# A change to a kernel

A Trainium2 kernel in raw Bass. Each change is traced through the code before it is run; then its result is given, and at the end why.

## The inputs

From the reference program:

~~~python
D_MODEL = 1024
BATCH = 1
SEQ = 256
DEPTH = 2
DEC_BATCH = 8
DEC_SEQ = 8
PAST_LEN = 1024
PAGE_SIZE = 128
N_MIXERS = 2
N_SWA_LAYERS = (DEPTH + 1) // 2
N_GLA_LAYERS = DEPTH // 2
SWA_HEAD_DIM = 64
SWA_HEADS = D_MODEL // SWA_HEAD_DIM
SWA_KV_HEADS = SWA_HEADS // 4
SWA_GROUP = SWA_HEADS // SWA_KV_HEADS
WINDOW = 128
SWA_BLOCK = 128
ROPE_THETA = 10000.0
GLA_HEADS = 4
GLA_KEY_DIM = D_MODEL // 2
GLA_VAL_DIM = D_MODEL
GLA_DK = GLA_KEY_DIM // GLA_HEADS
GLA_DV = GLA_VAL_DIM // GLA_HEADS
GLA_GATE_RANK = 16
GLA_GATE_NORMALIZER = 16.0
GLA_CHUNK = 64
N_EXPERTS = 64
TOP_K = 8
N_GROUPS = 8
TOPK_GROUPS = 4
EXPERT_FF = D_MODEL // 4
SHARED_FF = EXPERT_FF
ROUTED_SCALE = 2.5
MOE_BLOCK = 128
NORM_EPS = 1e-6
kernel_name = "hybrid_swa_gla_moe_adaln_step"
_drawn_inputs = setup_inputs
def setup_inputs(seed: int = 0) -> dict:
    key = jax.random.key(seed)
    ks = iter(jax.random.split(key, 40))
    f32 = jnp.float32
    def nrm(shape, scale):
        return jax.random.normal(next(ks), shape, f32) * scale
    D = D_MODEL
    qkv_w = (SWA_HEADS + 2 * SWA_KV_HEADS) * SWA_HEAD_DIM
    gla_in = 2 * GLA_KEY_DIM + 2 * GLA_VAL_DIM
    return {
        "x_prompt": nrm((BATCH, SEQ, D), 1.0),
        "x_sample": nrm((DEC_BATCH, DEC_SEQ, D), 1.0),
        "c_prompt": nrm((BATCH, D), 1.0),
        "c_sample": nrm((DEC_BATCH, D), 1.0),
        "cache_swa_k": nrm((N_SWA_LAYERS, DEC_BATCH, WINDOW, SWA_KV_HEADS, SWA_HEAD_DIM), 1.0),
        "cache_swa_v": nrm((N_SWA_LAYERS, DEC_BATCH, WINDOW, SWA_KV_HEADS, SWA_HEAD_DIM), 1.0),
        "state_gla": nrm((N_GLA_LAYERS, DEC_BATCH, GLA_HEADS, GLA_DK, GLA_DV), 0.5),
        "norm_mix_g": 1.0 + nrm((DEPTH, D), 0.05),
        "norm_ffn_g": 1.0 + nrm((DEPTH, D), 0.05),
        "final_g": 1.0 + nrm((D,), 0.05),
        "ada_w": nrm((DEPTH, D, 6 * D), 0.5 * D ** -0.5),
        "ada_b": nrm((DEPTH, 6 * D), 0.02),
        "swa_wqkv": nrm((N_SWA_LAYERS, D, qkv_w), D ** -0.5),
        "swa_sinks": nrm((N_SWA_LAYERS, SWA_HEADS), 0.5),
        "swa_wo": nrm((N_SWA_LAYERS, SWA_HEADS * SWA_HEAD_DIM, D), (SWA_HEADS * SWA_HEAD_DIM) ** -0.5),
        "gla_win": nrm((N_GLA_LAYERS, D, gla_in), D ** -0.5),
        "gla_wa1": nrm((N_GLA_LAYERS, D, GLA_GATE_RANK), D ** -0.5),
        "gla_wa2": nrm((N_GLA_LAYERS, GLA_GATE_RANK, GLA_KEY_DIM), GLA_GATE_RANK ** -0.5),
        "gla_ba": nrm((N_GLA_LAYERS, GLA_KEY_DIM), 0.1),
        "gla_norm_g": 1.0 + nrm((N_GLA_LAYERS, GLA_DV), 0.05),
        "gla_wo": nrm((N_GLA_LAYERS, GLA_VAL_DIM, D), GLA_VAL_DIM ** -0.5),
        "moe_router": nrm((DEPTH, D, N_EXPERTS), D ** -0.5),
        "moe_bias": nrm((DEPTH, N_EXPERTS), 0.01),
        "moe_wg": nrm((DEPTH, N_EXPERTS, D, EXPERT_FF), D ** -0.5),
        "moe_wu": nrm((DEPTH, N_EXPERTS, D, EXPERT_FF), D ** -0.5),
        "moe_wd": nrm((DEPTH, N_EXPERTS, EXPERT_FF, D), EXPERT_FF ** -0.5),
        "shared_wg": nrm((DEPTH, D, SHARED_FF), D ** -0.5),
        "shared_wu": nrm((DEPTH, D, SHARED_FF), D ** -0.5),
        "shared_wd": nrm((DEPTH, SHARED_FF, D), SHARED_FF ** -0.5),
    }
def setup_inputs(seed=0):
    import zlib
    import numpy as np
    out = dict(_drawn_inputs(seed))
    spreads = {}
    factors = {'swa_sinks': 7.515}
    for name, (base, spread) in spreads.items():
        noise = np.random.default_rng([zlib.crc32(name.encode()), seed]).standard_normal(out[name].shape)
        drawn = base * np.exp(spread * noise) if base else spread * noise
        out[name] = __import__('jax').numpy.asarray(drawn.astype(out[name].dtype))
    for name, factor in factors.items():
        out[name] = (out[name] * factor).astype(out[name].dtype)
    return out
~~~

## The kernel

This version passes the check below. Parts that the changes do not touch are left out, as marked.

~~~python
from contextlib import ExitStack
import concourse.bass as bass
import numpy as np
from concourse import mybir
F32 = mybir.dt.float32
F32R = mybir.dt.float32r
BF16 = mybir.dt.bfloat16
I32 = mybir.dt.int32
ALU = mybir.AluOpType
ACT = mybir.ActivationFunctionType
AX = mybir.AxisListType
P = 128
D = 1024
KC = D // P
SEQ = 256
DB, DT = 8, 8
NS = DB * DT
# ... lines 18 to 22 left out
G = HEADS // KVH
GH, DK, DV = 4, 128, 256
NE, FF = 64, 256
NGRP = 8
NGU, NDN = 5, 5
# ... lines 28 to 30 left out
GUW, DNW = 4096, 2048
# ... lines 32 to 53 left out
PASSES = pass_plan()
NP = len(PASSES)
# ... lines 56 to 161 left out
class Flag:
# ... lines 163 to 168 left out
    def wait(self, eng, n=None):
        n = self.n if n is None else n
        if n > 0:
            eng.wait_ge(self.h, n)
def decoder_step(nc, a, debug=None):
    with ExitStack() as ctx:
        names = {}
        def sb(name, shape, dt=F32, c=ctx):
            names[name] = names.get(name, -1) + 1
            return c.enter_context(nc.sbuf_tensor(f"s_{name}_{names[name]}", shape, dt))
        def sem(name):
            return ctx.enter_context(nc.semaphore(name))
        def flag(name):
            return Flag(sem(name))
        pair = [ctx.enter_context(nc.psum_tensor(f"banks{i}", [P, 2, 512], F32)) for i in range(2)]
        bank = [pair[i // 2][:, i % 2, :] for i in range(4)]
        ybank = ctx.enter_context(nc.psum_tensor("ybank", [P, 2, 512], F32))
        bank += [ybank[:, 0, :], ybank[:, 1, :]]
# ... lines 187 to 265 left out
        def root(act, i, b):
            act.wait_ge(N["sum_psum"], 2 * i + 2)
            act.copy(part_of[i], b[:, 0:T]).then_inc(N["part_full"], 1)
# ... lines 269 to 289 left out
        def chunk_normed(eng, i, k):
            eng.wait_ge(N["h_full"], KC * i + k + 1)
        def normed(eng, i):
            eng.wait_ge(N["h_full"], KC * (i + 1))
            eng.wait_ge(N["hs_full"], i + 1)
# ... lines 295 to 360 left out
        def ada_copy(act, n):
            act.wait_ge(item_used.h, ada_used[n])
            act.copy(asb[n % 2][:, :], ada_bank(n)[:, :]).then_inc(A["copied"], 1)
# ... lines 364 to 381 left out
        def front():
# ... lines 383 to 386 left out
            with ExitStack() as c:
# ... lines 388 to 464 left out
                def _(pe):
# ... lines 466 to 531 left out
                    def scores(u):
                        kind, x, ch = units_[u]
                        nh, nk = shape(u)
                        bk = pair[u % 2]
# ... lines 536 to 603 left out
                def _(act):
# ... lines 605 to 616 left out
                    def token_out(g):
# ... lines 618 to 624 left out
                        for x in range(2 if g == 3 else 1):
# ... lines 626 to 632 left out
                            last = act.copy(o, i_)
# ... lines 634 to 637 left out
                    def turned_out(f):
# ... lines 639 to 642 left out
                        if part_ < 2 and t == 2:
                            last = act.copy(qs[:, :, part_, :, :].rearrange("p b g t -> p g b t"),
                                            b.rearrange("p (g x) -> p g x", x=P)[:, :, 0:NS].rearrange("p g (b t) -> p g b t", t=DT))
                        elif part_ < 2:
                            last = act.copy(qT[:, 4 * part_:4 * part_ + 4, t0:t0 + tn], b.rearrange("p (j t) -> p j t", t=P)[:, :, 0:tn])
                        else:
                            last = act.copy(kT[:, :, t0:t0 + tn], b.rearrange("p (j t) -> p j t", t=P)[:, 0:2, 0:tn])
# ... lines 650 to 662 left out
                    for i in range(U + 3):
# ... lines 664 to 673 left out
                        if 2 <= i < U + 2:
# ... lines 675 to 680 left out
                            if nh == 2:
                                j = nk // P
                                last = act.copy(pT[u % 2].rearrange("p (h j) t -> p h j t", h=2)[:, :, 0:j, :],
                                                b.rearrange("p (h j t) -> p h j t", h=2, t=P)[:, :, 0:j, :])
                            else:
                                act.copy(pT[u % 2][:, 0, :], b[:, 0:P])
                                last = act.copy(pT[u % 2][0:NS, 1, :], b[0:NS, P:2 * P])
# ... lines 688 to 691 left out
                def _(dve):
# ... lines 693 to 733 left out
                    for i in range(U + 3):
                        if i == 2:
                            rope(2)
                        if i < U:
                            kind, x, ch = units_[i]
                            nh, nk = shape(i)
                            bk, s, q = pair[i % 2], sc[i % 3], st[:, i % 3, :, :]
# ... lines 741 to 763 left out
                            b = bank[6]
                            dve.wait_ge(F["o_psum"], u + 1)
                            if kind == "prompt":
                                last = dve.tensor_copy(oT[:, ch, P * x:P * x + P], b[:, 0:P])
                            else:
                                last = dve.tensor_copy(oT[:, :, SEQ + DT * x:SEQ + DT * x + DT], b[:, 0:64].rearrange("p (c t) -> p c t", t=DT))
                            last.then_inc(F["o_out"], 1)
                        if i - 1 in AT_SLOT:
                            ada_mod(dve, AT_SLOT[i - 1])
                out_projection(1, wo_slots, oT, mod[0][:, 16:24, :], mod[0][:, 32:40, :], mod[0][:, 24:32, :], lambda dve: None)
                for eng in (block.scalar, block.vector, block.gpsimd):
                    eng(lambda e: stored.wait(e))
        def gla():
# ... lines 777 to 783 stand in the diff
                s0_in = [sem(f"gla_state_in{h}") for h in range(GH)]
                qk = sb("qk", [P, 8, T], c=c)
                work = sb("work", [P, 3, D], c=c)
                flat = work[:, :, :].rearrange("p t d -> p (t d)")
                vt = work
                ke = [flat[:, 512 * i:512 * i + 512].rearrange("p (c i j) -> p c i j", c=2, j=64) for i in range(2)]
                qe = flat[:, 1024:2048].rearrange("p (h t) -> p h t", h=GH)
                koff = flat[:, 2048:2560].rearrange("p (h n j) -> p h n j", h=GH, n=2)
                qoff = flat[:, 2560:3072].rearrange("p (h n j) -> p h n j", h=GH, n=2)
                s0b = [sb(f"s0{i}", [P, DB, DV], c=c) for i in range(2)] + [hbuf[:, 0:DB * DV].rearrange("p (b e) -> p b e", b=DB)]
                s0 = [s0b[0], s0b[1], s0b[2], s0b[0]]
                kd = sb("kd", [P, GH, 2, P], c=c)
# ... lines 796 to 806 left out
                eb = qi = g_
# ... lines 808 to 817 left out
                def _(pool):
                    pool.wait_ge(S["acc_out"], 2)
# ... lines 820 to 857 left out
                def _(pe):
# ... lines 859 to 868 left out
                    for n in range(8):
# ... lines 870 to 872 left out
                        if n >= 3:
                            pe.wait_ge(G["qk_full"], n - 2)
# ... lines 875 to 879 left out
                        else:
                            last.then_inc(G["qk_psum"], 1)
                def used_by(n):
                    return (item_used.h, item_used.n - (1 if n < 4 else 0)) if n % 4 == 3 else (G["qk_psum"], n - n // 4 + 1)
# ... lines 884 to 886 left out
                def _(pe):
                    pe.wait_ge(G["qk_full"], 7)
                    r_groups = token_major(pe, (4, 5), ("r_psum", "r_full"))
                    for g in range(5):
# ... lines 891 to 893 left out
                        for u in (2 * g, 2 * g + 1):
                            h, n = order_u[u]
                            pe.wait_ge(G["ke_full"], u + 1)
# ... lines 897 to 908 left out
                    for h in range(GH):
                        pe.matmul(bank[6][0:NS, NS * h:NS * h + NS], ks[:, h, :], qi[:, h, SEQ:T], start=True, stop=True)
# ... lines 911 to 913 left out
                    pe.wait_ge(G["r_full"], 5)
# ... lines 915 to 945 left out
                    def prompt(u):
# ... lines 947 to 954 left out
                        if n:
                            pe.matmul(o[:, 0:DV], qi[:, h, P:2 * P], sp_[:, h, :], start=False, stop=True)
# ... lines 957 to 976 left out
                def _(act):
                    act.wait_ge(G["a1_psum"], 1)
                    act.copy(a1T[:, :], bank[7][:, 0:T]).then_inc(G["a1_full"], 1)
# ... lines 980 to 986 left out
                    def qk_out(n):
                        act.wait_ge(*qk_seen[n])
                        act.activation(qk[:, n, :], qk_bank[n % 3][:, 0:T], ACT.Copy, scale=DK ** -0.5 if n < 4 else 1.0).then_inc(G["qk_full"], 1)
                    def ke_exps(u):
# ... lines 991 to 1000 left out
                        last.then_inc(G["ke_exp"], 1)
# ... lines 1002 to 1004 left out
                    act.activation(eb[:, :, :], b_[:, :, :], ACT.Exp)
                    act.activation(ks[:, :, :], b_[:, :, SEQ:T], ACT.Exp, scale=-1.0)
                    act.wait_ge(G["diff_full"], 1)
                    for x in (qe, kd[:, :, :, :], koff, qoff):
                        act.activation(x, x, ACT.Exp)
                    act.activation(kds[:, :, :], kds[:, :, :], ACT.Exp).then_inc(G["decay_full"], 1)
# ... lines 1011 to 1014 left out
                    for g in range(4):
                        for u in (2 * g, 2 * g + 1):
                            act.wait_ge(G["at_psum"], u + 1)
                            act.copy(kdt[:, u, :], bank[4 + u % 2][:, 0:P]).then_inc(G["kdt_full"], 1)
                            if u + 2 < 8:
                                ke_exps(u + 2)
                    act.wait_ge(G["r_full"], 5)
# ... lines 1022 to 1047 left out
                    for k in range(KC):
                        act.wait_ge(G["oT_psum"], k + 1)
                        act.activation(qk[:, k, :], bank[k % 2][:, 0:T], ACT.Copy, scale=vt2[:, V2_GN + k % 2:V2_GN + k % 2 + 1]).then_inc(G["oT_full"], 1)
                @block.vector
                def _(dve):
# ... lines 1053 to 1071 left out
                    dve.tensor_tensor(kds[:, :, :].rearrange("p h (b t) -> p h b t", t=DT), bs[:, :, :, DT - 1:DT].to_broadcast([P, GH, DB, DT]), bs,
                                      ALU.subtract)
                    dve.wait_ge(G["scan_step"], 3)
                    dve.tensor_tensor(qe.rearrange("p h (x j) -> p h x j", j=16), b_[:, :, 0:SEQ].rearrange("p h (x j) -> p h x j", j=16),
                                      refs[:, :, :, :].rearrange("p h n x -> p h (n x)").unsqueeze(3).to_broadcast([P, GH, 16, 16]),
                                      ALU.subtract).then_inc(G["diff_full"], 1)
                    dve.wait_ge(G["decay_full"], 1)
                    dve.tensor_copy(ebl[:, :, 0], eb[:, :, SEQ - 1])
                    dve.tensor_copy(ebl[:, :, 1:9], eb[:, :, SEQ:T].rearrange("p h (b t) -> p h b t", t=DT)[:, :, :, DT - 1]).then_inc(G["scan_step"], 1)
                    dve.wait_ge(G["scan_step"], 4)
                    dve.wait_ge(G["qk_full"], 4)
                    q2 = qk[:, 0:4, 0:SEQ].rearrange("p h (n t) -> p h n t", n=2)
# ... lines 1084 to 1090 stand in the diff
                        kk = qk[:, 4 + h, P * n:P * n + P].rearrange("p (c j) -> p c j", c=2).unsqueeze(2).to_broadcast([P, 2, 4, 64])
                        dve.tensor_tensor(ke[u % 2], ke[u % 2], kk, ALU.mult).then_inc(G["ke_full"], 1)
                    dve.wait_ge(G["qk_full"], 8)
                    dve.tensor_tensor(kd[:, :, :, :], kd[:, :, :, :], k2, ALU.mult)
                    dve.tensor_tensor(koff, koff, k2[:, :, :, 0:64], ALU.mult)
                    ke_mult(0)
                    ke_mult(1)
                    dve.tensor_tensor(kds[:, :, :], kds[:, :, :], qk[:, 4:8, SEQ:T], ALU.mult)
                    dve.tensor_tensor(ks[:, :, :], ks[:, :, :], qk[:, 4:8, SEQ:T], ALU.mult)
                    def token_out(dst, g, seen, full):
                        b = bank[g % 2]
                        dve.wait_ge(*seen)
# ... lines 1103 to 1109 left out
                    for g in range(5):
                        token_out(rs, g, (G["r_psum"], g + 1) if g < 4 else (item_used.h, gates["r"]), "r_full")
# ... lines 1112 to 1123 left out
                    def keys_by_row(i):
# ... lines 1125 to 1130 left out
                        dve.tensor_copy(qz[i % 2][:, :, :].rearrange("p c (d x) -> p c d x", x=40)[:, :, :, 0:8],
                                        qi[:, h, SEQ:T].rearrange("p (c d t) -> p c d t", c=2, d=4)).then_inc(G["km_full"], 1)
# ... lines 1133 to 1189 left out
                        store_state(h, h)
                    pool.wait_ge(G["s0_out"], 64)
                out_projection(3, gwo_slots, qk, mod[1][:, 16:24, :], mod[1][:, 32:40, :], mod[1][:, 24:32, :],
                               lambda dve: dve.wait_ge(G["s0_out"], 64))
                for eng in (block.scalar, block.vector):
                    @eng
                    def _(e):
                        e.wait_ge(G["s0_out"], 64)
                        stored.wait(e)
        NQ = (NP + 1) // 2
        LOAD_ORDER = [r for experts in PASSES for r, _ in experts]
        pass_of = {r: p for p, experts in enumerate(PASSES) for r, _ in experts}
# ... lines 1202 to 1208 stand in the diff
        dn_count, last_dn = [0], [None] * NDN
        gu_of, dn_of = {}, {}
        def expert_slots(l):
            for r in LOAD_ORDER:
                s = units[0] % NGU
                units[0] += 1
                d = dn_count[0] % NDN
                dn_count[0] += 1
                slot_in[s].n += 32
                down_in[d].n += 16
                gu_of[(l, r)] = (s, slot_in[s].n, last_item[s])
                dn_of[(l, r)] = (d, down_in[d].n, last_dn[d])
                last_item[s] = (S["gu_full"], l * NP + pass_of[r] + 1)
                last_dn[d] = (S["y_full"], 2 * (l * NP + pass_of[r] + 1))
        def expert_stream(l, dn_ring):
            wg, wu, wd = a["moe_wg"][l], a["moe_wu"][l], a["moe_wd"][l]
            @block.sync
            def _(sp):
                sp.wait_ge(S["order_full"], l + 1)
                for r in LOAD_ORDER:
# ... lines 1229 to 1237 left out
                    sp.dma_start(dn_ring[:, d, :], wd[e].rearrange("(p f) n -> p (f n)", p=P)).then_inc(down_in[d].h, 16)
# ... lines 1239 to 1248 left out
        def moe(l):
            with ExitStack() as c:
                dn_ring = sb("dn_ring", [P, NDN, DNW], c=c)
                expert_slots(l)
                expert_stream(l, dn_ring)
# ... lines 1254 to 1256 left out
                wovS = sb("wovS", [P, 3, NE], c=c)
                wpartS = sb("wpartS", [P, 5, NE, 2], F32R, c=c)
                ovh = sb("ovh", [P, 2, T], c=c)
# ... lines 1260 to 1264 left out
                with ExitStack() as c1:
                    tok32 = sb("tok32", [P, 3, D], c=c1)
                    slc, mm = (sb(n, [P, 3, NE], c=c1) for n in ("slc", "mm"))
                    mb2 = sb("mb2", [P, 3, 2, NE], BF16, c=c1)
                    t8 = sb("t8", [P, 24, 8], c=c1)
                    gs, gm, m8 = (sb(n, [P, 3, 8], c=c1) for n in ("gs", "gm", "m8"))
                    gr = sb("gr", [P, 3, 8], c=c1)
                    sm = sb("sm", [P, 3, 2], c=c1)
                    sigT = sb("sigT", [P, 2, P], c=c1)
                    pw = sb("pw", [P, 3, 2, NE], c=c1)
                    pwT = sb("pwT", [P, 3, P], c=c1)
                    keyr, over, perm = (sb(n, [P, NE], c=c1) for n in ("keyr", "over", "perm"))
                    cols = sb("cols", [P, 8], c=c1)
                    ones_b = upper_b[:, 2, :]
                    @block.gpsimd
# ... lines 1280 to 1285 stand in the diff
                                pool.wait_ge(S["tok_lo"], 3 * l + 2)
                            hi = htok[:, t, 0, :] if t < 2 else htok2[0:NS, :]
                            lo = htok[:, t, 1, :] if t < 2 else htok2[NS:P, :]
                            pool.tensor_tensor(lo, tok32[0:tn, t, :], hi.bitcast(F32), ALU.subtract).then_inc(S["tok_lo"], 1)
                    logit, logit2, R1 = bank[6], bank[4][0:NE, 0:NS], bank[6][:, 256:320]
                    @block.tensor
                    def _(pe):
                        aux_in.wait(pe)
                        for k in range(KC):
                            chunk_normed(pe, 2 * l + 1, k)
                            for t in range(2):
                                last = pe.matmul(logit[64 * t:64 * t + 64, 0:P], router[:, k, :], hT[:, k, P * t:P * t + P],
                                                 start=(k == 0), stop=(k == KC - 1))
                        last.then_inc(S["r_psum"], 1)
# ... lines 1300 to 1302 left out
                        last.then_inc(S["r_psum"], 1)
# ... lines 1304 to 1317 left out
                        pe.transpose(W2[:, 64:128], sigT[0:64, 1, :], ident[0:64, 0:64]).then_inc(S["r_psum"], 1)
# ... lines 1319 to 1363 left out
                    def _(act):
                        act.wait_ge(S["r_psum"], 3 * l + 1)
                        act.activation(sigT[:, 0, :], logit[:, 0:P], ACT.Sigmoid).then_inc(S["r_sig"], 1)
                        act.wait_ge(S["r_psum"], 3 * l + 2)
                        act.activation(sigT[0:NE, 1, :].rearrange("p (u t) -> p u t", u=2), logit2.unsqueeze(1).to_broadcast([NE, 2, NS]),
                                       ACT.Sigmoid).then_inc(S["r_sig"], 1)
                        for n, (t, k4) in enumerate((t, k4) for t in range(3) for k4 in range(2)):
# ... lines 1371 to 1375 left out
                            act.copy(tok32[0:tn, t, :].rearrange("p (m a) -> p m a", m=8)[:, :, 64 * k4:64 * k4 + 64], src)
                            act.copy(hi.rearrange("p (m a) -> p m a", m=8)[:, :, 64 * k4:64 * k4 + 64], src).then_inc(S["tok_hi"], 1)
                        act.wait_ge(S["sh_psum"], 2 * l + 1)
                        act.activation(ovh[:, 0, :], bank[2][:, 0:T], ACT.Silu).then_inc(S["sh_silu"], 1)
                        act.wait_ge(S["pw_psum"], l + 1)
                        act.copy(pwT[:, :, :], W1[:, 0:384].rearrange("p (t n) -> p t n", n=P)).then_inc(S["pwT_full"], 1)
                        act.wait_ge(S["sh_psum"], 2 * l + 2)
                        act.activation(ovh[:, 1, :], bank[4][:, 0:T], ACT.Silu).then_inc(S["sh_silu"], 1)
                    @block.vector
                    def _(dve):
                        dve.wait_ge(S["r_psum"], 3 * l + 3)
# ... lines 1387 to 1427 left out
                        dve.tensor_copy(order[0:1, :], W0[0:1, 384:448]).then_inc(S["order_full"], 1)
                        dve.wait_ge(S["order_full"], l + 1)
# ... lines 1430 to 1438 left out
                        dve.tensor_tensor(ovh[:, 0, :], ovh[:, 0, :], bank[3][:, 0:T], ALU.mult).then_inc(S["sh_h"], 1)
# ... lines 1440 to 1445 left out
                        dve.tensor_tensor(wpartS[:, 1:4:2, :, 0], w_[:, 0:2, :], wpartS[:, 0:4:2, :, 0].bitcast(F32), ALU.subtract)
                        dve.tensor_tensor(wpartS[NS:P, 4, :, 0], w_[NS:P, 2, :], wpartS[NS:P, 4, :, 0].bitcast(F32), ALU.subtract)
                        step(dve.tensor_tensor(wovS[:, :, :], posS[:, :, :], cc("caprow").unsqueeze(1).to_broadcast([P, 3, NE]), ALU.subtract))
                        step(dve.tensor_scalar(wovS[:, :, :], wovS[:, :, :], -BIG, None, ALU.is_ge))
                        step(dve.tensor_tensor(wovS[:, :, :], wovS[:, :, :], w_, ALU.mult))
                        dve.wait_ge(S["sh_silu"], 2 * l + 2)
                        dve.tensor_tensor(ovh[:, 1, :], ovh[:, 1, :], bank[5][:, 0:T], ALU.mult).then_inc(S["sh_h"], 1)
                c2 = ExitStack()
                sel = [sb(f"sel{i}", [P, 3, 2 * P], F32R, c=c2) for i in range(2)]
                gt = [sb(f"gt{i}", [P, 448], F32R, c=c2) for i in range(2)]
                yhi, ylo = (sb(n, [P, 2, 512], F32R, c=c2) for n in ("yhi", "ylo"))
                sg, hh = (sb(n, [P, FF], c=c2) for n in ("sg", "hh"))
# ... lines 1458 to 1464 stand in the diff
                def _(pe):
                    def fill(q, f):
                        b = (W1, W2)[f % 2]
                        width = P * min(2, NP - 2 * q)
                        for m in (2 * f, 2 * f + 1):
                            for n, (w, s) in enumerate(shown):
                                last = pe.matmul(b[:, 256 * (m % 2):256 * (m % 2) + width], w[:, m * P:(m + 1) * P], sel[q % 2][:, s, 0:width],
                                                 start=(n == 0), stop=(n == 4))
                        last.then_inc(S["fill_full"], 1)
                    def slot_weights(p):
                        ranks, q, o = [r for r, _ in PASSES[p]], p // 2, P * (p % 2)
                        n2 = 2 * len(ranks)
# ... lines 1477 to 1480 left out
                    def combine(p):
                        pe.wait_ge(S["y_low"], 2 * (l * NP + p + 1))
                        pe.wait_ge(S["gt_full"], l * NP + p + 1)
                        g = gt[p % 2]
                        for y in (yhi, ylo):
                            for t in range(2):
                                for half in range(2):
                                    pe.matmul(acc[(t, half)], g[:, t * P:(t + 1) * P], y[:, half, :], start=False,
                                              stop=(p == NP - 1 and y is ylo))
                            for half in range(2):
                                last = pe.matmul(bank[6][:, :], g[:, 320 - 64 * half:448 - 64 * half], y[:, half, :], start=False,
                                                 stop=(p == NP - 1 and y is ylo and half == 1))
                        return last
                    slot_in[sd_].wait(pe, sd_n)
                    pe.wait_ge(S["sh_h"], 2 * (l + 1))
                    for t, (t0, tn) in enumerate(TILES):
                        for half in range(2):
                            for f in range(2):
                                last = pe.matmul(acc[(t, half)], ovh[:, f, t0:t0 + tn], shd[:, f, 512 * half:512 * half + 512],
                                                 start=(f == 0), stop=False)
                    item_used.up(pe.drain())
                    pe.wait_ge(S["tok_lo"], 3 * (l + 1))
                    for f in range(4):
                        pe.wait_ge(S["sel_full"], l * NQ + 1)
                        if f >= 2:
                            pe.wait_ge(S[("fill_act", "fill_dve")[f % 2]], 2 * l * NQ + 1)
# ... lines 1507 to 1512 stand in the diff
                        pe.wait_ge(S["fill_dve"], 2 * (l * NQ + q + 1))
                        pe.wait_ge(S["hT_full"], l * (NP + 1) + p + 1)
                        for r in ranks:
                            s, n, _ = gu_of[(l, r)]
                            pe.wait_ge(slot_in[s].h, n)
                        for k in range(KC):
                            for r, o, n in groups:
                                w = gu_ring[:, gu_of[(l, r)][0], :].rearrange("p (u k n) -> p k u n", u=2, n=FF)
                                last = pe.matmul(W0[o:o + n, :], xg4[:, p % 3, k, o:o + n], w[:, k, :, :],
                                                 start=(k == 0), stop=(k == KC - 1))
                        last.then_inc(S["gu_full"], 1)
                        if q + 1 < NQ:
                            if p:
                                pe.wait_ge(S["y_low"], 2 * (l * NP + p))
# ... lines 1527 to 1529 left out
                        pe.wait_ge(S["hh_full"], l * NP + p + 1)
                        for f in range(2):
                            last = pe.transpose(W0[:, f * P:(f + 1) * P], hh[:, f:FF:2], ident)
                        if p + 1 < NP:
# ... lines 1534 to 1537 left out
                        pe.wait_ge(S["hT_full"], l * (NP + 1) + p + 2)
                        if q + 1 < NQ:
                            pe.wait_ge(S["fill_act"], 2 * (l * NQ + q + 1) + p % 2 + 1)
                            pe.wait_ge(S["fill_dve"], 2 * (l * NQ + q + 1) + p % 2 + 1)
                        for r in ranks:
                            d, n, _ = dn_of[(l, r)]
                            pe.wait_ge(down_in[d].h, n)
                        for half in range(2):
                            for f in range(2):
                                for r, o, n in groups:
                                    w0 = D * f + 512 * half
                                    last = pe.matmul((W1, W2)[half][o:o + n, :], hTs[:, f, o:o + n],
# ... lines 1550 to 1556 stand in the diff
                    def fill_out(q, f):
                        act.wait_ge(S["fill_full"], 4 * (l * NQ + q) + f + 1)
                        src = W1.rearrange("p (m h s) -> p h m s", h=2, s=P)
                        b0 = 2 * q % 3
                        if 2 * q + 1 < NP and b0 < 2:
                            last = act.copy(xg4[:, b0:b0 + 2, 2 * f:2 * f + 2, :], src)
                        else:
                            for h in range(min(2, NP - 2 * q)):
                                last = act.copy(xg4[:, (b0 + h) % 3, 2 * f:2 * f + 2, :], src[:, h, :, :])
                        last.then_inc(S["fill_act"], 1)
                    def slot_out(p):
                        names = [r for r, _ in PASSES[p]]
                        for r, o, n in column_groups(PASSES[p]):
                            j = names.index(r)
                            last = act.copy(wsl[p % 2][o:o + n, :], W0[o:o + n, 256 + 2 * j:258 + 2 * j])
                        return last
                    act.wait_ge(S["h_kept"], 16 * (l + 1))
                    fill_out(0, 0)
                    fill_out(0, 2)
# ... lines 1576 to 1581 stand in the diff
                            fill_out(p // 2 + 1, 2 * (p % 2))
                        act.wait_ge(S["tr_full"], l * (NP + 1) + p + 2)
                        last = act.copy(hTs[:, :, :], W0[:, 0:FF].rearrange("p (f s) -> p f s", s=P))
                        if p + 1 < NP:
                            last = slot_out(p + 1)
                        last.then_inc(S["hT_full"], 1)
                        for half in range(2):
# ... lines 1589 to 1595 stand in the diff
                        for h in range(min(2, NP - 2 * q)):
                            experts = PASSES[2 * q + h]
                            caps = [cap for _, cap in experts]
                            if len(set(caps)) == 1:
                                n, cap, r0 = len(experts), caps[0], experts[0][0]
                                last = dve.tensor_tensor(sel[q % 2][:, :, h * P:(h + 1) * P].rearrange("p t (e s) -> p t e s", s=cap),
                                                         cc("slot")[:, 0:cap].unsqueeze(1).unsqueeze(1).to_broadcast([P, 3, n, cap]),
                                                         posS[:, :, r0:r0 + n].unsqueeze(3).to_broadcast([P, 3, n, cap]), ALU.is_equal)
                            else:
                                for r, cap, o in places(experts):
                                    last = dve.tensor_tensor(sel[q % 2][:, :, h * P + o:h * P + o + cap],
                                                             cc("slot")[:, 0:cap].unsqueeze(1).to_broadcast([P, 3, cap]),
                                                             posS[:, :, r:r + 1].to_broadcast([P, 3, cap]), ALU.is_equal)
                        last.then_inc(S["sel_full"], 1)
                    def fill_out(q, f):
                        dve.wait_ge(S["fill_full"], 4 * (l * NQ + q) + f + 1)
                        src = W2.rearrange("p (m h s) -> p h m s", h=2, s=P)
                        b0 = 2 * q % 3
                        if 2 * q + 1 < NP and b0 < 2:
                            last = dve.tensor_copy(xg4[:, b0:b0 + 2, 2 * f:2 * f + 2, :], src)
                        else:
                            for h in range(min(2, NP - 2 * q)):
                                last = dve.tensor_copy(xg4[:, (b0 + h) % 3, 2 * f:2 * f + 2, :], src[:, h, :, :])
                        last.then_inc(S["fill_dve"], 1)
                    dve.wait_ge(S["tok_lo"], 3 * (l + 1))
                    select(0)
                    select(1)
                    dve.wait_ge(S["h_kept"], 16 * (l + 1))
# ... lines 1624 to 1629 stand in the diff
                        if p // 2 + 1 < NQ:
                            fill_out(p // 2 + 1, 2 * (p % 2) + 1)
                        dve.tensor_scalar(gt[p % 2][:, :], cc("token"), wsl[p % 2][:, 1:2], None, ALU.is_equal).then_inc(S["gt_full"], 1)
                        if p % 2 and (p + 3) // 2 < NQ:
                            select((p + 3) // 2)
# ... lines 1635 to 1652 stand in the diff
                    ada_gap(2)
                    next_norm(c, l, i, acct, gate, mod[1][:, 8:16, :], mod[1][:, 0:8, :])
# ... lines 1655 to 1660 stand in the diff
                last = pe.transpose(b[:, t0:t0 + tn], acct[0:tn, t, m * P:(m + 1) * P], ident[0:tn, 0:tn])
            last.then_inc(S["back_psum"], 1)
        def next_norm(c, l, i, acct, gate, scale, shift):
            sq_of[i] = sb("sq", [P, 4, T], c=c)
            part_of[i] = sb("part", [P, T], c=c)[:, :]
            asb[:] = [sb(f"asb{x}", [P, 512], c=c) for x in range(2)]
            turn = (W0, W1, W2)
            @block.tensor
            def _(pe):
                pe.wait_ge(S["acc_out"], 2 * (l + 1))
                for m in range(KC):
                    back(pe, l, i, acct, turn[m % 3], m, 3)
# ... lines 1673 to 1688 left out
            def _(dve):
                for m in range(KC):
                    dve.wait_ge(S["back_psum"], KC * l + m + 1)
# ... lines 1692 to 1695 left out
        def final(c, l, i, acct, gate):
            E = {n: sem("final_" + n) for n in ("x_psum", "scaled", "sample_full", "y_full", "out")}
# ... lines 1698 to 1704 left out
            out = [ybank, pair[1], pair[0]]
# ... lines 1706 to 1708 left out
            def _(pe):
# ... lines 1710 to 1714 left out
                pe.wait_ge(S["acc_out"], 2 * (l + 1))
                for m in range(KC):
                    back(pe, l, i, acct, turn[m % 2], m, 2)
# ... lines 1718 to 1738 left out
            def _(dve):
                dve.memset(stt[:, :, :], 1.0).then_inc(E["y_full"], 1)
                for m in range(KC):
                    dve.wait_ge(S["back_psum"], KC * l + m + 1)
# ... lines 1743 to 1749 left out
                dve.scalar_tensor_tensor(yt[:, 0, :], flat_out(0), stt[:, 2, 0:1], g_row, ALU.mult, ALU.mult).then_inc(E["y_full"], 1)
                dve.wait_ge(E["scaled"], 2)
                dve.tensor_tensor(yt[:, 1, :], yt[:, 1, :], g_row, ALU.mult).then_inc(E["y_full"], 1)
# ... lines 1753 to 1760 left out
            def _(sp):
                for t in range(2):
                    sp.wait_ge(E["y_full"], 2 + t)
                    sp.dma_start(a["y_prompt"][0, P * t:P * t + P, :], yt[:, t, :]).then_inc(E["out"], 16)
                sp.wait_ge(E["out"], 32)
            @block.gpsimd
            def _(pool):
                stored.wait(pool)
        def rest(l, dn_ring, wovS, dg, ovh):
            w_in, rows, dg_in, up_in, silu_in, h_in, sums_in = (sem(f"rest_{n}{l}") for n in ("w", "rows", "dg", "up", "silu", "h", "sums"))
            wg, wu, wd = a["moe_wg"][l], a["moe_wu"][l], a["moe_wd"][l]
            gw = dn_ring[:, 0:2, :].rearrange("p s n -> p (s n)").rearrange("p (k n) -> p k n", n=512)
# ... lines 1773 to 1783 stand in the diff
                        for w, o in ((wg, 0), (wu, FF)):
                            act.dma_start(gw[:, :, o:o + FF], w[e].rearrange("(k p) n -> p k n", p=P)).then_inc(w_in, 16)
                        act.dma_start(dw, wd[e].rearrange("(f p) n -> p f n", p=P)).then_inc(w_in, 16)
                        for f in range(2):
# ... lines 1788 to 1795 stand in the diff
                        last.then_inc(dg_in, 1)
                        dve.wait_ge(rows, it + 1)
                        for f in range(2):
                            dve.wait_ge(silu_in, it * 2 + (f + 1))
                            dve.tensor_tensor(ovh[:, f, :], ovh[:, f, :], W2[:, 0:T], ALU.mult).then_inc(h_in, 1)
# ... lines 1801 to 1808 stand in the diff
                        for t, (t0, tn) in enumerate(TILES):
                            last = pe.matmul(W0[:, t0:t0 + tn], ones[0:tn, :], dg[0:tn, t0:t0 + tn], start=True, stop=True)
                        last.then_inc(rows, 1)
                        pe.wait_ge(w_in, it * 48 + 48)
                        for f in range(2):
                            if f:
                                pe.wait_ge(h_in, it * 4 + 2)
                            for u, b in ((0, W1), (1, W2)):
                                for k in range(KC):
                                    last = pe.matmul(b[:, 0:T], gw[:, k, FF * u + P * f:FF * u + P * f + P], hT[:, k, :],
                                                     start=(k == 0), stop=(k == KC - 1))
                            last.then_inc(up_in, 1)
                        pe.wait_ge(h_in, it * 4 + 4)
                        for t, (t0, tn) in enumerate(TILES):
                            for half in range(2):
                                for f in range(2):
# ... lines 1825 to 1831 stand in the diff
            units[0] += 1
            stream(slot, parts)
            return slot, slot_in[slot].n
        def ada_next(n, slot, used):
            l, r = ROUNDS[n]
            stream(slot, weights(a["ada_w"][l, r]), used)
            ada_slots.append(slot)
            ada_in.append(slot_in[slot].n)
        def ada_gap(i):
            for n in ada_pair(i):
                slot = units[0] % NGU
                units[0] += 1
# ... lines 1844 to 1895 left out
~~~

## The check

Each version is built for the chip and then run in the instruction-level simulator with its race detector on. The run must end, and the outputs must be finite and agree with the reference within bounds. A version can fail by a data race, a semaphore race, a deadlock, NaN or inf, wrong values, a read of memory that it has not written, or a refusal by the build. The simulator fills memory that was never written with NaN and refuses most reads of bytes that still belong to an earlier tile.

## Change 1, to the kernel above

~~~diff
--- before.py
+++ after.py
@@ -777,7 +777,7 @@
             with ExitStack() as c:
                 G = {n: sem("gla_" + n) for n in (
                     "zeroed", "a1_psum", "a1_full", "gate_psum", "gate_full", "neg_full", "exp_full", "ln_full", "scan_step", "b_full",
-                    "diff_full", "qk_psum", "qk_full", "decay_full", "qprod_full", "ke_exp", "ke_full", "r_psum", "r_full",
+                    "diff_full", "qk_psum", "qk_full", "decay_full", "ke_exp", "ke_full", "r_psum", "r_full",
                     "at_psum", "at_full", "kdt_full", "samp_psum", "samp_full", "v_psum", "v_full", "silu_full", "o_psum", "sq_full", "o_full",
                     "sp_full", "km_full", "so_psum", "so_out", "st_psum", "st_full", "s0_out", "sum_full", "rstd_full",
                     "scaled", "oT_psum", "oT_full")}
@@ -1084,7 +1084,7 @@
                     k2 = qk[:, 4:8, 0:SEQ].rearrange("p h (n t) -> p h n t", n=2)
                     dve.tensor_tensor(qe, qe, qk[:, 0:4, 0:SEQ], ALU.mult)
                     dve.tensor_tensor(qoff, qoff, q2[:, :, :, 64:P], ALU.mult)
-                    dve.tensor_tensor(qi[:, :, :], eb[:, :, :], qk[:, 0:4, :], ALU.mult).then_inc(G["qprod_full"], 1)
+                    dve.tensor_tensor(qi[:, :, :], eb[:, :, :], qk[:, 0:4, :], ALU.mult)
                     def ke_mult(u):
                         h, n = order_u[u]
                         dve.wait_ge(G["ke_exp"], u + 1)
@@ -1202,7 +1202,7 @@
         SEMS = ("r_psum", "r_sig", "tok_psum", "tok_hi", "tok_lo", "sh_psum", "sh_silu", "sh_h", "topk_full",
                 "cnt_psum", "pw_full", "pw_psum", "pwT_full", "perm_full", "sort_psum", "order_full", "h_kept",
                 "sel_full", "fill_full", "fill_act", "fill_dve", "gu_full", "silu_full", "hh_full", "tr_full", "hT_full",
-                "gt_full", "y_full", "y_high", "y_low", "acc_full", "acc_out", "back_psum")
+                "gt_full", "y_full", "y_high", "y_low", "acc_full", "acc_out", "acc_out2", "back_psum")
         S = {n: sem(n) for n in SEMS}
         order = sb("order", [P, NE], I32)
         excess = sb("excess", [P, 2], I32)
@@ -1280,6 +1280,7 @@
                     def _(pool):
                         normed(pool, 2 * l + 1)
                         pool.dma_start(h_saved, hbuf[:, 0:KC * T]).then_inc(S["h_kept"], 16)
+                        pool.wait_ge(S["order_full"], l + 1)
                         for t, (t0, tn) in enumerate(TILES):
                             pool.wait_ge(S["tok_hi"], 6 * l + 2 * t + 2)
                             if t == 2:
@@ -1458,7 +1459,7 @@
                 hTs = sb("hTs", [P, 2, P], c=c2)
                 wsl = [sb(f"wsl{i}", [P, 2], c=c2) for i in range(2)]
                 dg = sb("dg", [P, T], c=c2)
-                rest_pe, rest_act, rest_dve = rest(l, dn_ring, wovS, dg, ovh)
+                any_left, rest_pe, rest_act, rest_dve = rest(l, dn_ring, wovS, dg, ovh)
                 xg4 = hbuf[:, :].rearrange("p (b k s) -> p b k s", b=3, s=P)
                 shown = [(htok[:, 0, 0, :], 0), (htok[:, 0, 1, :], 0), (htok[:, 1, 0, :], 1), (htok[:, 1, 1, :], 1), (htok2[:, :], 2)]
                 @block.tensor
@@ -1507,6 +1508,8 @@
                         fill(0, f)
                     slot_weights(0).then_inc(S["tr_full"], 1)
                     for p in range(NP):
+                        if p == NP - 1:
+                            left = any_left(pe)
                         groups, q = column_groups(PASSES[p]), p // 2
                         ranks = [r for r, _ in PASSES[p]]
                         pe.wait_ge(S["fill_act"], 2 * (l * NQ + q + 1))
@@ -1550,7 +1553,7 @@
                                                      dn_ring[:, dn_of[(l, r)][0], w0:w0 + 512], start=(f == 0), stop=(f == 1))
                             last.then_inc(S["y_full"], 1)
                     pe.wait_ge(S["y_low"], 2 * (l + 1) * NP)
-                    rest_pe(pe)
+                    rest_pe(pe, left)
                     combine(NP - 1).then_inc(S["acc_full"], 1)
                 @block.scalar
                 def _(act):
@@ -1576,6 +1579,8 @@
                     act.wait_ge(S["tr_full"], l * (NP + 1) + 1)
                     slot_out(0).then_inc(S["hT_full"], 1)
                     for p in range(NP):
+                        if p == NP - 1:
+                            left = any_left(act)
                         act.wait_ge(S["gu_full"], l * NP + p + 1)
                         act.activation(sg[:, :], W0[:, 0:FF], ACT.Silu).then_inc(S["silu_full"], 1)
                         if p // 2 + 1 < NQ:
@@ -1589,7 +1594,7 @@
                             act.wait_ge(S["y_full"], 2 * (l * NP + p) + half + 1)
                             act.copy(yhi[:, half, :], (W1, W2)[half]).then_inc(S["y_high"], 1)
                     act.wait_ge(S["y_low"], 2 * (l + 1) * NP)
-                    rest_act(act)
+                    rest_act(act, left)
                 @block.vector
                 def _(dve):
                     def select(q):
@@ -1624,6 +1629,8 @@
                     fill_out(0, 1)
                     fill_out(0, 3)
                     for p in range(NP):
+                        if p == NP - 1:
+                            left = any_left(dve)
                         dve.wait_ge(S["silu_full"], l * NP + p + 1)
                         dve.wait_ge(S["hT_full"], l * (NP + 1) + p + 1)
                         dve.scalar_tensor_tensor(hh[:, :], sg[:, :], wsl[p % 2][:, 0:1], W0[:, FF:2 * FF], ALU.mult, ALU.mult).then_inc(S["hh_full"], 1)
@@ -1635,18 +1642,20 @@
                         for half in range(2):
                             dve.wait_ge(S["y_high"], 2 * (l * NP + p) + half + 1)
                             dve.tensor_tensor(ylo[:, half, :], (W1, W2)[half], yhi[:, half, :].bitcast(F32), ALU.subtract).then_inc(S["y_low"], 1)
-                    rest_dve(dve)
+                    rest_dve(dve, left)
                 acct = hbuf[:, :].rearrange("p (t d) -> p t d", d=D)
                 @block.scalar
                 def _(act):
                     act.wait_ge(S["acc_full"], l + 1)
-                    act.copy(acct[:, 0, :], ybank[:, :, :].rearrange("p a b -> p (a b)"))
                     act.copy(acct[0:NS, 2, 0:512], bank[6][0:NS, :])
-                    act.copy(acct[0:NS, 2, 512:1024], bank[6][NS:P, :]).then_inc(S["acc_out"], 1)
+                    act.copy(acct[0:NS, 2, 512:1024], bank[6][NS:P, :])
+                    act.copy(acct[:, 0, 0:512], ybank[:, 0, :]).then_inc(S["acc_out"], 1)
+                    act.copy(acct[:, 0, 512:1024], ybank[:, 1, :]).then_inc(S["acc_out2"], 1)
                 @block.vector
                 def _(dve):
                     dve.wait_ge(S["acc_full"], l + 1)
-                    dve.tensor_copy(acct[:, 1, :], pair[1][:, :, :].rearrange("p a b -> p (a b)")).then_inc(S["acc_out"], 1)
+                    dve.tensor_copy(acct[:, 1, 0:512], pair[1][:, 0, :]).then_inc(S["acc_out"], 1)
+                    dve.tensor_copy(acct[:, 1, 512:1024], pair[1][:, 1, :]).then_inc(S["acc_out2"], 1)
                 c2.close()
                 gate, i = mod[l][:, 40:48, :], 2 * (l + 1)
                 if l == 0:
@@ -1655,6 +1664,8 @@
                 else:
                     final(c, l, i, acct, gate)
         def back(pe, l, i, acct, b, m, lag):
+            if m == KC // 2:
+                pe.wait_ge(S["acc_out2"], 2 * (l + 1))
             if m >= lag:
                 pe.wait_ge(N["x_full"], KC * (i - 1) + m - lag + 1)
             for t, (t0, tn) in enumerate(TILES):
@@ -1773,11 +1784,11 @@
             dw = dn_ring[:, 2, :].rearrange("p (f n) -> p f n", f=2)
             h_back = sem(f"rest_hT{l}")
             def any_left(eng):
-                eng.wait_ge(S["gt_full"], (l + 1) * NP)
+                eng.wait_ge(S["gt_full"], l * NP + 1)
                 return eng.value_load(excess[0:1, 0:1], min_val=0, max_val=T) > 0
-            def rest_act(act):
+            def rest_act(act, left):
                 act.wait_ge(S["y_full"], 2 * (l + 1) * NP)
-                with act.If(any_left(act)):
+                with act.If(left):
                     act.dma_start(hbuf[:, 0:KC * T], h_saved).then_inc(h_back, 16)
                     with act.Fori(0, NE) as it:
                         e = act.value_load(order[0:1, bass.ds(it, 1)], min_val=0, max_val=NE - 1)
@@ -1788,8 +1799,8 @@
                             act.wait_ge(up_in, it * 2 + (f + 1))
                             act.activation(ovh[:, f, :], W1[:, 0:T], ACT.Silu).then_inc(silu_in, 1)
                         act.wait_ge(sums_in, it + 1)
-            def rest_dve(dve):
-                with dve.If(any_left(dve)):
+            def rest_dve(dve, left):
+                with dve.If(left):
                     with dve.Fori(0, NE) as it:
                         for t, (t0, tn) in enumerate(TILES):
                             last = dve.tensor_scalar(dg[0:tn, t0:t0 + tn], ident[0:tn, 0:tn], wovS[0:tn, t, bass.ds(it, 1)], None, ALU.mult)
@@ -1801,8 +1812,8 @@
                             dve.wait_ge(h_in, it * 4 + (2 * f + 1))
                             dve.tensor_tensor(ovh[:, f, :], ovh[:, f, :], W0[:, 0:T], ALU.mult).then_inc(h_in, 1)
                         dve.wait_ge(sums_in, it + 1)
-            def rest_pe(pe):
-                with pe.If(any_left(pe)):
+            def rest_pe(pe, left):
+                with pe.If(left):
                     pe.wait_ge(h_back, 16)
                     with pe.Fori(0, NE) as it:
                         pe.wait_ge(dg_in, it + 1)
@@ -1825,7 +1836,7 @@
                                     last = pe.matmul(acc[(t, half)], ovh[:, f, t0:t0 + tn], dw[:, f, 512 * half:512 * half + 512],
                                                      start=False, stop=False)
                         last.then_inc(sums_in, 1)
-            return rest_pe, rest_act, rest_dve
+            return any_left, rest_pe, rest_act, rest_dve
         qkv_slots, qkv_in, win_slots, win_in = [], [], {}, {}
         def stream_next(parts):
             slot = units[0] % NGU
~~~

### Trace

1. Diff by hunk.
- `"qprod_full"` leaves the G names, and the `qi` product loses its `then_inc`.
- `"acc_out2"` joins S.
- Pool gains `pool.wait_ge(S["order_full"], l + 1)` after the `h_saved` DMA and before the `tok_lo` loop.
- `rest` also returns `any_left`. PE, ACT and DVE call it at the top of pass NP-1 and pass `left` into `rest_*`.
- The wait in `any_left` drops from `(l + 1) * NP` to `l * NP + 1`.
- The accumulator copies to `acct` are reordered and split at column 512. First halves increment `acc_out`, second halves `acc_out2`.
- `back` waits on `acc_out2` at m = 4.

2. `qprod_full`. Could some reader of `qi` still need it? A remaining lookup of the removed name in G would raise a KeyError, and the diff edits no waiter, so no removed wait exists. The PE reads `qi[:, h, SEQ:T]` after its loop over `pe.wait_ge(G["ke_full"], u + 1)`. The `ke_full` increments sit on DVE instructions issued after the `qi` product. The PSUM page of the Trainium skill describes the VectorE queue as strict FIFO with updates firing on completion, so `ke_full` >= 1 implies `qi` is written. The product of `kd`, issued before `ke_mult(0)` without an increment, is published the same way. The DVE's own later read, the copy into `qz`, sits behind `token_out`'s `dve.wait_ge(*seen)`. Its values for g < 4 are `r_psum` increments, made by the PE, but the exact PE point is partly unprinted. No wait on that read was removed here, since only an increment nobody waited on has gone.

3. Semaphore count. One name is removed from G and one added to S. The net is zero if both live to the end, as `sem` enters `ctx`. The semaphore limit is not approached further.

4. Pool's new wait. Question: does `order_full` depend on `tok_lo`? The printed increment is `dve.tensor_copy(order[0:1, :], W0[0:1, 384:448]).then_inc(S["order_full"], 1)`, one per layer: 1 for l=0, 2 for l=1. The printed consumers of `tok_lo` are the pool itself (3l+2 at t=2), the PE before `fill`, and the DVE before `select(0)`. The last two follow the router blocks in program order. `order_full` needs the sort on PE and DVE, whose middle lines are left out. Among printed router lines none waits on `tok_lo`. The `h_kept` DMA is issued before the wait, so its consumers are not held back.

5. Does the later `tok_lo` expose `tok32`, whose space is freed with c1 and may be taken by `sel`? The DVE writes `sel` after `dve.wait_ge(S["tok_lo"], 3 * (l + 1))`. ACT writes `wsl` after `tr_full`, which the PE increments after its own `tok_lo` wait; `sg` and `yhi` follow. ACT's early `fill_out(0, 0)` targets `hbuf` and needs `fill_full`, also behind the PE wait. Every c2 writer stays behind the pool's last read.

6. `any_left` at `gt_full >= l*NP + 1`. Who writes `excess`? That line is left out. No printed c2 instruction of the DVE writes it: `select`, `fill_out`, `hh`, `gt`, `ylo` are all there. A write by the DVE in the router block is earlier on its queue than the pass-0 `gt`, so the first increment covers it. For l=1 the wait is NP+1, past that layer's write; layer 0 totals only NP. Layer 0's load now happens earlier, so the overwrite by layer 1 is no nearer.

7. Can the move hang? At p = NP-1 the DVE has issued `gt` for passes 0..NP-2. 320 tokens times 8 experts is 2560 slots, and a pass has 128, so unless pairs are diverted to the overflow path NP is near 20 or above; in any case the xg4 ring of three and the pipeline code assume several passes. The self-wait is met from p=0. The PE reaches p=NP-1 after `y_low` waits of earlier passes, so `gt_full` has passed 1.

8. Does `left` survive? It is an expression over a value loaded on the same engine. No printed line between the load and `with act.If(left)` loads or rewrites a register; the loads of `order` are inside the If. The value is also per engine: each function makes its own.

9. The old wait on all NP gts also preceded `rest_*`. What loses ordering?
- ACT: the DMA into `hbuf` and those into `dn_ring` follow `act.wait_ge(S["y_full"], 2 * (l + 1) * NP)`, when the PE has finished reading `xg4` and the ring.
- PE: it writes W0..W2 after `y_low` of 2(l+1)NP; readers of W0 in the last pass (sg, hh, hTs) precede y. `combine` waits `gt_full` of l*NP+p+1 = (l+1)NP itself.
- DVE: `dg` has no other earlier writer in the layer, and `wovS` lies well before the `gt` of pass 0.

10. Accumulator evacuation. After `acc_full`, ACT copies bank 6 rows 0..63 and 64..127, then ybank[:,0], `acc_out`, then ybank[:,1], `acc_out2`. The DVE copies pair[1] halves with the same signals. The engines read different banks. Shapes are 512 against 512, fp32, legal for both. Destinations cover all old columns: t=0 and t=1 both halves, t=2 both halves on 64 rows.

11. `back`: it reads `acct[0:tn, t, m*P:(m+1)*P]`. m=0..3 ends at column 512, inside the first halves; t=2 is complete before ACT's `acc_out`. m=4 starts at 512 and now has `pe.wait_ge(S["acc_out2"], 2 * (l + 1))`. Counts: two increments per layer, 2 then 4. Both callers loop over all eight m, so the wait is always reached.

12. Could the PE overwrite bank 3 or 5 while its second half is being evacuated? Within `next_norm`, m=0..3 write `turn` banks W0..W2, which serve beside the live accumulators and so are distinct from them. Anything after the loop follows `acc_out2`. In `final`, `out = [ybank, pair[1], pair[0]]`, with loop lines 1718 onward unprinted. With 1024 columns over two banks, chunks 0..3 go to the first bank and 4..7 to the second, so an interleaved transpose of chunk m-1 reaches the second bank only after the m=4 wait. That placement is not printed for certain.

13. The other `acc_out` waiter is GLA's `pool.wait_ge(S["acc_out"], 2)`. Does it now pass too early? The instructions outstanding then touch only the second halves of `acct` in `hbuf`, and PSUM, which the pool cannot access. A pool write to `hbuf` on this wait alone would already conflict with the `back` reads, so it must be covering other recycled space. `sel`, `gt`, `yhi`, `ylo` are dead by `acc_full`.

14. Weighing. No printed line gives a fault. The riskiest new access is the PE's read of `acct` after only the first halves are done, closed by the `acc_out2` wait at m = 4. Residual risk is an unprinted write to banks 3 or 5 in `final`, or the unprinted writer of `excess`. The forecast is a pass.

Verdict before the run: it passes the check (chance of passing: 83 in 100).

### Result

The version passed the check. It also gave the right result on a Trainium2 chip.

## Why change 1 passed

A near version failed with a data race:

~~~text
PsumBankConflict: PSUM bank conflict (core 0): PE WRITE(bank6) and the earlier Activation READ(bank6) both use PSUM bank 6, partitions 64-95, and nothing orders them: the earlier instruction is Activation instruction #839 and engine PE is only synchronized with Activation instructions through #837.
Prior Instruction I-13378 : ACT TensorCopy out=[dt.float32@s_hbuf_0_set+2560:[[3072, 64], [1, 512]]] in=[dt.float32@bank6_set+32768:[[512, 64], [1, 512]]]  update:S[acc_out2]++1
[cut]
~~~

From that version to this one:

~~~diff
--- before.py
+++ after.py
@@ -1648,8 +1648,8 @@
                 def _(act):
                     act.wait_ge(S["acc_full"], l + 1)
-                    act.copy(acct[:, 0, 0:512], ybank[:, 0, :])
-                    act.copy(acct[0:NS, 2, 0:512], bank[6][0:NS, :]).then_inc(S["acc_out"], 1)
-                    act.copy(acct[:, 0, 512:1024], ybank[:, 1, :])
-                    act.copy(acct[0:NS, 2, 512:1024], bank[6][NS:P, :]).then_inc(S["acc_out2"], 1)
+                    act.copy(acct[0:NS, 2, 0:512], bank[6][0:NS, :])
+                    act.copy(acct[0:NS, 2, 512:1024], bank[6][NS:P, :])
+                    act.copy(acct[:, 0, 0:512], ybank[:, 0, :]).then_inc(S["acc_out"], 1)
+                    act.copy(acct[:, 0, 512:1024], ybank[:, 1, :]).then_inc(S["acc_out2"], 1)
                 @block.vector
                 def _(dve):
~~~

The break-prone place is bank 6 in the accumulator evacuation. Two semaphores now release the PE: `acc_out` before the first call of `back`, and `acc_out2` inside `back` only at `if m == KC // 2`. Any bank that the PE rewrites between these two waits must be fully read before `acc_out`, unless another wait orders the PE's write behind the read.

In the passing version ACT copies `bank[6][0:NS, :]` and `bank[6][NS:P, :]`, then `ybank[:, 0, :]`, which carries `acc_out`. ScalarE's queue is strict FIFO and an engine's update fires on completion, as the PSUM page of the Trainium skill states, so `acc_out` covers both reads of bank 6. Only `ybank[:, 1, :]` and `pair[1][:, 1, :]` remain for `acc_out2`.

The near version copied `bank[6][NS:P, :]` last, with `acc_out2`. The message shows that copy: source offset 32768 is 64 × 512, partition 64; destination offset 2560 is 2 × 1024 + 512. It is ACT #839, while the PE was synchronized only through #837, which by the order of the four copies is the one carrying `acc_out`. The PE then wrote bank 6. Its instruction is cut off; likely it belongs to the norm or final code. The deciding rule, from the message and the same page, is that two engines on one bank and quadrant need an order.

The trace in hindsight. The forecast was right. Steps 10 and 11 decided it: step 10 lists both bank 6 copies before `acc_out`, and step 11 has "t=2 is complete before ACT's `acc_out`". They use this for the `acct` reads. Step 12, which asks about PE overwrites, names only bank 3 and bank 5 and never asks why bank 6 is safe, the place where the near version broke. Step 12's chunk placement in `final`, step 6's writer of `excess` and step 13's purpose of the pool wait rested on left-out lines or a guess. The pass shows only that none of the three hid a fault in the simulator's run; it does not confirm the placement or the purpose.

To carry over. When one completion semaphore over PSUM evacuation is split in two, list for each bank its last read and the first PE write after each wait. In a bank reused between the waits, every quadrant that the PE rewrites must be wholly read before the first increment, unless another wait orders the PE's write behind the read.
